# A change to a kernel

A Trainium2 kernel in Tile. Each change is traced through the code before it is run; then its result is given, and at the end why.

## The inputs

From the reference program:

~~~python
D_MODEL = 1024
BATCH = 1
SEQ = 128
DEPTH = 2
DEC_BATCH = 1
DEC_SEQ = 256
PAST_LEN = 128
GRID_W = 64
EPS = 1e-6
NEG_INF = -1e30
ROPE_BASE = 10000.0
BLOCK = 128
WINDOW = 128
HEAD_DIM = 64
RET_HEADS = 4
RET_WIDTH = RET_HEADS * HEAD_DIM
HY_WIDTH = 256
HY_ORDER = 2
HY_BANDS = 8
HY_POS_DIM = 1 + 2 * HY_BANDS
HY_FILTER_HIDDEN = 64
HY_DECAY_SLOW = 3.07
HY_DECAY_FAST = 15.35
GQA_Q_HEADS = 4
GQA_KV_HEADS = 2
GQA_GROUPS = GQA_Q_HEADS // GQA_KV_HEADS
MLA_HEADS = 4
MLA_Q_RANK = 256
MLA_KV_RANK = 128
MLA_NOPE = 64
MLA_ROPE = 32
MLA_V = 64
D_FF = 2816
RET_IN = 4 * RET_WIDTH
HY_IN = (HY_ORDER + 1) * HY_WIDTH
GQA_IN = (GQA_Q_HEADS + 2 * GQA_KV_HEADS) * HEAD_DIM
MLA_IN = MLA_Q_RANK + MLA_KV_RANK + MLA_ROPE
IN_WIDTH = RET_IN + HY_IN + GQA_IN + MLA_IN
MIX_WIDTH = RET_WIDTH + HY_WIDTH + GQA_Q_HEADS * HEAD_DIM + MLA_HEADS * MLA_V
kernel_name = 'hybrid_flow_trunk_ctx_prefix_step'
_first_inputs = setup_inputs
_narrow_inputs = setup_inputs
~~~

The reference program's inputs, by name, type and shape:

~~~text
x_prompt: float32 [1, 128, 1024]
x_sample: float32 [1, 256, 1024]
state_ret: float32 [1, 2, 2, 4, 64, 64]
cache_gqa_k: float32 [1, 2, 2, 128, 64]
cache_gqa_v: float32 [1, 2, 2, 128, 64]
cache_mla_ckv: float32 [1, 2, 128, 128]
cache_mla_krope: float32 [1, 2, 128, 32]
c: float32 [1, 1024]
c_ctx: float32 [1024]
ada_w: float32 [2, 1024, 6144]
ada_b: float32 [2, 6144]
norm_g: float32 [2, 4, 1024]
w_in: float32 [2, 1024, 2720]
ret_decay_logit: float32 [2, 2, 4]
ret_gn_g: float32 [2, 256]
hy_short_w: float32 [2, 3, 768]
hy_short_b: float32 [2, 768]
hy_w1: float32 [2, 17, 64]
hy_b1: float32 [2, 64]
hy_w2: float32 [2, 64, 64]
hy_b2: float32 [2, 64]
hy_w3: float32 [2, 64, 1024]
hy_decay: float32 [2, 2, 256]
hy_bias: float32 [2, 2, 256]
gqa_sink: float32 [2, 4]
mla_q_norm: float32 [2, 256]
mla_kv_norm: float32 [2, 128]
mla_w_uq: float32 [2, 256, 384]
mla_w_uk: float32 [2, 128, 256]
mla_w_uv: float32 [2, 128, 256]
w_out: float32 [2, 1024, 1024]
ffn_w_up: float32 [2, 1024, 5632]
ffn_conv_w: float32 [2, 3, 2816]
ffn_conv_b: float32 [2, 2816]
ffn_w_down: float32 [2, 2816, 1024]
~~~

## The kernel

This version passes the check below. Parts that the changes do not touch are left out, as marked.

~~~python
from contextlib import ExitStack, nullcontext
import numpy as np
import concourse.bass as bass
import concourse.tile as tile
from concourse import mybir
from concourse._compat import with_exitstack
F32 = mybir.dt.float32
F32R = mybir.dt.float32r
BF16 = mybir.dt.bfloat16
I32 = mybir.dt.int32
ACTF = mybir.ActivationFunctionType
ALU = mybir.AluOpType
AX = mybir.AxisListType
PSUM = bass.MemoryType.PSUM
DEPTH = 2
D = 1024
DFF = 2816
NF = DFF // 128
TP = 386
C0 = [0, 130, 258]
T0 = [0, 128, 256]
EPS = 1e-6
GRID_W = 64
START_ORDER = """
Wz Lfz LcT Lfw2 Lcst0 Lfw3 a0 Ldec0 a1 Lcflt Ldec1 Lfbias x0 a2 x1 a3 x2 ab W W W m1 cs y0 k0 W W W W W W W mb
m2 idb g0 g1 y1 W W W W W W W A0 W W W W W W k1 hs u0 F020 F021 w02 F011 w01 F010 F001 v020 w00 v021 u1 A1 sa0
v010 F120 v011 e02 w12 d02 B01 E01 F121 c0 w10 F111 D01 F000 v000 v001 B00 v120 v121 C01 C00 sb0 w11 F110 d00
e12 d12 A2 F100 P0 sa1 E00 v110 R0 p01 p00 v111 v100 S01 N0 q01 S00 sa2 sb2 a4 C02 B11 c2 P2 c1 R2 F101 e11 a5
sb1 za0 zv0 D11 P1 v101 ta0 q00 A3 p02 C10 R1 A4 tv0 N2 N1 a6 A5 p10 B10 za2 A6 a7 za1 A7 ta1 as ta2 wt1 aT
wt0 S10 ct2 vc ct0 C11 ha0 wt2 q10 ct1 ia0 hv0 zv1 la0 S11 K00 ct3 ct4 p11 iv0 s10 ha1 e10 lv0 zv2 ct5 q11 ia1
ha2 tv1 C12 ia2 s11 La1 K10 La2 tv2 K20 S02 K01 K02 hv2 hv1 p12 d10 S12 K11 q12 iv2 iv1 K12 lv2 lv1 K21 s12
# ... lines 32 to 53 stand in the diff
yb0 p0 r0 n0 xb0 xa0
"""
def _rope(n, dim):
    f = np.float32
    rows = np.repeat(np.arange(n // GRID_W, dtype=f), GRID_W)
    cols = np.tile(np.arange(GRID_W, dtype=f), n // GRID_W)
    q = dim // 4
    inv = (f(10000.0) ** (-np.arange(q, dtype=f) / f(q))).astype(f)
    ang = np.concatenate([rows[:, None] * inv, cols[:, None] * inv], axis=-1).astype(f)
    return np.cos(ang.astype(np.float64)), np.sin(ang.astype(np.float64))
def _zfeat(n):
    f = np.float32
    t = np.arange(n, dtype=f) / f(n)
    bands = np.arange(1, 9, dtype=f)
    ang = (f(2.0 * np.pi) * t[:, None] * bands).astype(f).astype(np.float64)
    return np.concatenate([t[:, None].astype(np.float64), np.cos(ang), np.sin(ang)], axis=-1), t
def _consts():
    p = np.arange(128)
    c0, c, cf = {}, {}, {}
    c0["ident"] = np.eye(128)
    perm = np.zeros((128, 128))
    perm[p ^ 32, p] = 1.0
    c["perm"] = perm
    c["iup"] = np.broadcast_to(np.arange(1, 257)[None], (128, 256))
    cos, sin = _rope(256, 64)
    c["rc"] = np.tile(np.concatenate([cos, cos], 1).T, (2, 1))
    c["rs"] = np.tile(np.concatenate([-sin, sin], 1).T, (2, 1))
    cos, sin = _rope(256, 32)
    mt = np.zeros((128, 256))
    mt[64:96] = np.concatenate([cos, cos], 1).T
    mt[96:128] = np.concatenate([-sin, sin], 1).T
    c["mrope"] = mt
    kc = np.concatenate([cos, cos], 1).reshape(2, 128, 32).transpose(1, 0, 2)
    ks = np.concatenate([-sin, sin], 1).reshape(2, 128, 32).transpose(1, 0, 2)
    c["kc"] = kc.reshape(128, 64)
    c["ks"] = ks.reshape(128, 64)
    w256 = (2 * np.arange(256) + 1) * np.pi / 512
    w128 = (2 * np.arange(128) + 1) * np.pi / 256
    a = np.outer(p + 0.5, w256)
    c["fc"] = np.cos(a)
# ... lines 94 to 115 left out
    c0["col"] = col
# ... lines 117 to 119 left out
    c0["addc"] = a3
# ... lines 121 to 130 left out
    return c0, c, cf, {"z": z, "mask": np.concatenate([m0, m1], 1), "lag": np.arange(384)[None, :] - 128 - p[:, None]}
# ... lines 132 to 150 left out
def _layout(i):
    A = {}
    c0, c, cf, ct = _consts()
    A.update({k: v.astype(np.float32) for k, v in ct.items()})
    A["cst0"], coff0 = _cat(c0)
# ... lines 156 to 234 left out
def trunk(ctx: ExitStack, tc: tile.TileContext, A, O, offs, depth=DEPTH):
    nc = tc.nc
    coff0, coff, foff, poff, moff = offs
    V, S, G, T = nc.vector, nc.scalar, nc.gpsimd, nc.tensor
    per = ctx.enter_context(tc.tile_pool(name="per", reuse_waits="tile", bufs=1))
    hm = ctx.enter_context(tc.tile_pool(name="hm", reuse_waits="tile", bufs=6))
    wr = ctx.enter_context(tc.tile_pool(name="wr", bufs=5))
    wh = ctx.enter_context(tc.tile_pool(name="wh", reuse_waits="tile", bufs=3))
    lpp = ctx.enter_context(tc.tile_pool(name="lpp", reuse_waits="tile", bufs=2))
    sm = ctx.enter_context(tc.tile_pool(name="sm", reuse_waits="tile", bufs=4))
# ... lines 245 to 253 left out
    zero8 = per.tile([128, 8], F32, name="zero8")
    V.memset(zero8, 0.0)
    dr = ctx.enter_context(tc.tile_pool(name="dr", reuse_waits="tile", bufs=1, space=bass.MemoryType.DRAM))
    xd = dr.tile([3, 128, D], F32, name="xd")
    gd = dr.tile([4, 2, D], F32, name="gd")
    x = [None] * 3
    def open_x():
        p = tc.tile_pool(name="xp", reuse_waits="tile", bufs=1)
        pool = p.__enter__()
        for t in range(3):
            x[t] = pool.tile([128, D], F32, tag=f"x{t}", name=f"x{t}")
        return p
    def load_x(src, eng, ts=range(3)):
        for t in ts:
            eng.dma_start(out=x[t], in_=src[t])
    def close_x(p, save):
        if save:
            for t in range(3):
                nc.scalar.dma_start(out=xd[t], in_=x[t])
        p.__exit__(None, None, None)
    one = per.tile([128, 34], F32, name="one")
    V.memset(one, 0.0)
    V.memset(one[:, 1:2], 1.0)
    cT = per.tile([128, 8, 2], F32, name="cT")
    cs = per.tile([128, 8, 32], F32, name="cs")
    V.memset(cs, 0.0)
    th0 = per.tile([128, 8, 2], F32, name="th0")
    def silu_c():
        S.activation(out=th0, in_=cT, func=ACTF.Tanh, scale=0.5)
        V.scalar_tensor_tensor(out=th0, in0=th0, scalar=1.0, in1=cT, op0=ALU.add, op1=ALU.mult)
        V.tensor_scalar(cs[:, :, 0:2], th0, 0.5, None, ALU.mult)
    def rstd(ss, n, d):
        b = sm.tile([128, 16], F32, tag="ra", name="ra", bufs=2)[:, 0:n]
        y = sm.tile([128, 16], F32, tag="ry", name="ry", bufs=2)[:, 0:n]
        u = sm.tile([128, 16], F32, tag="ru", name="ru", bufs=2)[:, 0:n]
        S.activation(out=y, in_=ss, func=ACTF.Sqrt, scale=1.0 / d, bias=col(14))
        V.tensor_scalar(b, ss, -0.5 / d, -0.5 * EPS, ALU.mult, ALU.add)
        V.reciprocal(y, y)
        V.tensor_tensor(out=u, in0=y, in1=y, op=ALU.mult)
        V.tensor_tensor(out=u, in0=u, in1=b, op=ALU.mult)
        V.scalar_tensor_tensor(out=y, in0=u, scalar=1.5, in1=y, op0=ALU.add, op1=ALU.mult)
        return y
# ... lines 296 to 301 stand in the diff
    def banks6(name):
        b = [bank("m" if i < 5 else "n", name) for i in range(6)]
        return [b[2 * t:2 * t + 2] for t in range(3)]
    def split(src, hi, lo, eng=None):
        S.copy(hi, src)
        (eng or V).tensor_tensor(out=lo, in0=src, in1=hi, op=ALU.subtract)
    def wraw(src, n=1024):
        raw = wr.tile([128, 1024], F32, tag="raw", name="raw")[:, 0:n]
        nc.sync.dma_start(out=raw, in_=src)
        return raw
    def wparts(n=1024, pool=None, bufs=4):
        kw = {"bufs": bufs} if pool is not None else {}
        return [(pool or wh).tile([128, 1024], F32R, tag=g, name="w" + g, **kw)[:, 0:n] for g in ("hi", "lo")]
    def wsplit(raw, hi, lo, h, eng=None):
        n = raw.shape[1] // 2
        sl = slice(h * n, h * n + n)
        split(raw[:, sl], hi[:, sl], lo[:, sl], eng)
    def wunit(src, n=1024, pool=None, bufs=4, eng=None):
        raw = wraw(src, n)
        hi, lo = wparts(n, pool, bufs)
        for h in range(2):
            wsplit(raw, hi, lo, h, eng)
        return hi, lo
    def mm3(out, ah, al, bh, bl, start, stop):
        T.matmul(out, ah, bh, start=start, stop=False)
        T.matmul(out, ah, bl, start=False, stop=False)
        T.matmul(out, al, bh, start=False, stop=stop)
    class Ada:
        def __init__(self, l, g, places="r" * 16):
            self.l, self.g, self.places = l, g, places
            self.raws, self.ps, self.k0, self.sb = {}, None, 0, None
        def load(self, k):
            rows = self.raws[k] = []
            for c in range(2):
                pool, tag = {"r": (wr, "raw"), "h": (wh, "hi"), "l": (wh, "lo")}[self.places[2 * k + c]]
                raw = pool.tile([128, 1024], F32, tag=tag, name="araw")
                nc.sync.dma_start(out=raw, in_=A["ada"][self.l, 2 * self.g + c, k])
                rows.append(raw)
        def mm(self, k, tag="n", last=7):
            if k == self.k0:
                self.ps = bank(tag, "adaps")
            rows = self.raws.pop(k)
            for j in range(4):
                T.matmul(self.ps[32 * j:32 * j + 32, :], cs[:, k, :], rows[j // 2][:, 512 * (j % 2):512 * (j % 2) + 512],
                         start=(k == self.k0), stop=(k == last))
        def sums(self):
            return lpp.tile([128, 512], F32, tag="sb", name="sb", bufs=1)
        def hold(self, k0):
            self.sb, self.k0 = self.sums(), k0
            V.tensor_copy(self.sb, self.ps)
        def load_end(self):
            l, g = self.l, self.g
            if g:
                self.bg = wr.tile([128, 1024], F32, tag="raw", name="abg")
                nc.sync.dma_start(out=self.bg, in_=A["adag"][l, g])
            else:
                self.bg = sm.tile([128, 6, 4, 2], F32, tag="abv", name="abv", bufs=1)
                nc.sync.dma_start(out=self.bg, in_=A["adav"][l])
        def end(self):
            if self.sb is not None:
                V.tensor_tensor(out=self.sb, in0=self.ps, in1=self.sb, op=ALU.add)
# ... lines 363 to 366 left out
            if self.g:
                ab, ag = self.bg[:, 0:512], self.bg[:, 512:1024]
                V.scalar_tensor_tensor(out=sb, in0=src, scalar=cc("addc", self.g, self.g + 1), in1=ab, op0=ALU.add, op1=ALU.add)
# ... lines 370 to 377 left out
        def vec(self, out):
            l, g, bg = self.l, self.g, self.bg
            tp = self.tp[:, :, :, 0:2]
            vec = lpp.tile([128, 4, 4, 2], F32, tag=f"vec{g}", name=f"vec{g}")
            for j in range(4):
                if g:
                    V.tensor_copy(vec[:, j], tp[:, j])
                else:
                    V.tensor_tensor(out=vec[:, j], in0=tp[:, j], in1=bg[:, j], op=ALU.add)
            if g:
                gate_rows(self.sb, 0 if g == 1 else 2, 2 * (l % 2) + g - 1)
            else:
                V.scalar_tensor_tensor(out=vec[:, 2:4], in0=vec[:, 2:4], scalar=1.0, in1=bg[:, 4:6], op0=ALU.add, op1=ALU.mult)
            out[l, g] = vec
    def ada(a, out, k1=8, part=False):
        for k in range(a.k0, k1):
            a.load(k)
            a.mm(k, last=k1 - 1)
            if k < k1 - 1:
                yield
        if part:
            a.hold(k1)
        else:
            a.load_end()
            a.end()
            a.columns()
            a.vec(out)
        yield
    def ada_last(a, out):
        a.columns()
        a.vec(out)
        yield
    class AdaV(Ada):
        def __init__(self, l, g, pool):
            super().__init__(l, g)
            self.pool = pool
        def sums(self):
            return self.pool.tile([128, 512], F32, tag="avs", name="avs")
        def rows(self, out):
            acc = self.pool.tile([128, 2, 2, 1024], F32, tag="avc", name="avc")
            for k in range(8):
# ... lines 419 to 430 stand in the diff
            for v in range(2):
                for j in range(4):
                    T.matmul(ps[32 * j:32 * j + 32, :], one[:, 1 - v:33 - v], acc[:, v, j // 2, 512 * (j % 2):512 * (j % 2) + 512],
                             start=(v == 0), stop=(v == 1))
            self.end()
            self.columns(ps)
            self.vec(out)
            yield
    def gate_rows(sb, j0, slot):
        for r in range(2):
            for h in range(2):
                q = 32 * (j0 + h) + r
                nc.scalar.dma_start(out=gd[slot, r:r + 1, 512 * h:512 * h + 512], in_=sb[q:q + 1, :])
    def gate_tiles(ggp):
        return [ggp.tile([128, D], F32, tag="gg", name="gg", bufs=2) for _ in range(2)]
    def gate_load(gg, slot, r):
        nc.sync.dma_start(out=gg[r], in_=gd[slot, r:r + 1, :].to_broadcast([128, D]))
    def load_lp(l):
        t = lpp.tile([128, A["lp"].shape[2]], F32, tag="lp", name="lp")
        nc.sync.dma_start(out=t, in_=A["lp"][l])
        def get(name, a=0, b=None):
            o, w = poff[name]
            return t[:, o + a:o + (w if b is None else b)]
        return t, get
    def lp_tables(t, get):
        fh = lpp.tile([128, NF, 4], F32, tag="ffh", name="ffh")
        V.tensor_scalar(fh.rearrange("p f t -> p (f t)"), get("ffc"), 0.5, None, ALU.mult)
        lg = get("lg")
        W = lg.shape[1]
        e = sm.tile([128, W], F32, tag="lge", name="lge", bufs=1)
        s = sm.tile([128, W], F32, tag="lgs", name="lgs", bufs=1)
        s2 = sm.tile([128, W], F32, tag="lgs2", name="lgs2", bufs=1)
        pol = sm.tile([128, W], F32, tag="lgp", name="lgp", bufs=1)
        lgt = lpp.tile([128, W], F32, tag="lgt", name="lgt")
        S.activation(out=e, in_=lg, func=ACTF.Abs)
        S.activation(out=e, in_=e, func=ACTF.Exp, scale=-1.0)
        V.tensor_scalar(s, e, 2.0, None, ALU.add)
        V.reciprocal(s, s)
        V.tensor_tensor(out=s, in0=e, in1=s, op=ALU.mult)
        V.tensor_tensor(out=s2, in0=s, in1=s, op=ALU.mult)
        V.tensor_scalar(pol, s2, 2.0 / 19, 2.0 / 17, ALU.mult, ALU.add)
        for d in (15, 13, 11, 9, 7, 5, 3, 1):
            V.tensor_tensor(out=pol, in0=pol, in1=s2, op=ALU.mult)
            V.tensor_scalar(pol, pol, 2.0 / d, None, ALU.add)
        V.tensor_tensor(out=pol, in0=pol, in1=s, op=ALU.mult)
        V.scalar_tensor_tensor(out=lgt, in0=lg, scalar=0.0, in1=pol, op0=ALU.min, op1=ALU.subtract)
        return get, fh, lgt
    def rettab(lgt, tmp, lag):
        nlg = sm.tile([128, 12], F32, tag="nlg", name="nlg", bufs=1)
        V.tensor_scalar(nlg, lgt, -1.0, None, ALU.mult)
        tab = per.tile([128, 4, 384], F32, tag="tab", name="tab")
        for h in range(4):
# ... lines 483 to 485 left out
            V.tensor_tensor(out=tab[:, h], in0=tab[:, h], in1=t2, op=ALU.add)
            S.activation(out=tab[:, h], in_=tab[:, h], func=ACTF.Exp)
            V.tensor_tensor(out=tab[:, h, 128:256], in0=tab[:, h, 128:256], in1=ident, op=ALU.add)
        kd = per.tile([128, 4, 2], F32, tag="kd", name="kd")
        S.activation(out=kd[:, :, 0], in_=lgt[:, 0:4], func=ACTF.Exp, scale=col(12))
        S.activation(out=kd[:, :, 1], in_=lgt[:, 4:8], func=ACTF.Exp, scale=col(13))
        return tab, kd, lgt
    def filter_steps(fp, st, sps):
        fz = fp.tile([18, 640], F32, tag="fz", name="fz")
        w2 = fp.tile([128, 128], F32, tag="fw2", name="fw2")
        wh3 = wh.tile([128, 1024], F32R, tag="hi", name="wh3")
# ... lines 497 to 514 left out
        def arg(j):
            a = fp.tile([128, 384], F32, tag="sna", name="sna")
            k = fp.tile([128, 384], F32, tag="snk", name="snk")
            V.tensor_scalar(k, bk[j], float(1 / (2 * np.pi)), 12582912.0, ALU.mult, ALU.add)
            V.tensor_scalar(k, k, 12582912.0, None, ALU.subtract)
            V.scalar_tensor_tensor(out=a, in0=k, scalar=-6.28125, in1=bk[j], op0=ALU.mult, op1=ALU.add)
            V.scalar_tensor_tensor(out=a, in0=k, scalar=-(2 * np.pi - 6.28125), in1=a, op0=ALU.mult, op1=ALU.add)
            V.tensor_scalar(a, a, 3.1415925, -3.1415925, ALU.min, ALU.max)
            hid["a"] = a
        def sine(j):
            if j:
                hid["hi"] = fp.tile([128, 384], F32R, tag="hhi", name="hhi")
                S.activation(out=hid["hi"], in_=hid["a"], func=ACTF.Sin)
            hid[j] = fp.tile([128, 384], F32, tag=f"h{j}", name=f"h{j}")
            S.activation(out=hid[j], in_=hid["a"], func=ACTF.Sin)
# ... lines 530 to 532 left out
        def magnitude(l):
            S.activation(out=dec[:, l], in_=dec[:, l], func=ACTF.Abs)
        def window(l, t):
            wnd[l, t] = fp.tile([128, 512], F32, tag="wnd", name="wnd", bufs=3)
            S.activation(out=wnd[l, t], in_=dec[:, l], func=ACTF.Exp, scale=col(t))
# ... lines 538 to 549 left out
        st["g0"], st["g1"], st["hs"] = (lambda: upper3(0)), (lambda: upper3(1)), hidden
# ... lines 551 to 554 left out
        def lag_zero(l, t):
            V.tensor_tensor(out=f[l, t][0:1, :, 0], in0=f[l, t][0:1, :, 0],
                            in1=bias[:, l].rearrange("p (o c) -> p o c", o=2), op=ALU.add)
        def pair(l, t, d, eng):
            p, nm, op = ((ge, "ge", ALU.add), (go, "go", ALU.subtract))[d]
# ... lines 560 to 570 left out
        def spec_c(l, b):
            j = 3 + 3 * b
            sp[l, b] = sps[l][:, b] if sps[l] is not None else fp.tile([128, 2, 512], F32, tag="spl", name="spl", bufs=2)
            for i in range(2):
                S.activation(out=sp[l, b][:, i], in_=bk["s", l, b, 0], func=ACTF.Copy, scale=col(j + i))
        def spec_s(l, b):
            j = 4 + 3 * b
            for i in range(2):
                V.scalar_tensor_tensor(out=sp[l, b][:, i], in0=bk["s", l, b, 1], scalar=col(j + i), in1=sp[l, b][:, i],
                                       op0=ALU.mult, op1=ALU.add)
# ... lines 581 to 603 left out
    def half_tiles(name, pads):
        t = []
        for _ in range(2):
            a = hm.tile([128, 4, TP], F32R, tag="hm", name=name)
            if pads:
                G.tensor_copy(a[:, :, 128:130], zero8.rearrange("p (a b) -> p a b", a=4))
# ... lines 610 to 613 left out
        hi, lo = (a[0], b[0]), (a[1], b[1])
# ... lines 615 to 617 left out
    def root_steps(np_, st, src, sq, pre, root, prep, newton, nq):
        b = sm.tile([128, 2], F32, tag="rb", name="rb", bufs=6)
        y = sm.tile([128, 2], F32, tag="rz", name="rz", bufs=6)
        sx = sm.tile([128, 2], F32, tag="sx", name="sx", bufs=6)
        def square(h):
            jk = np_.tile([128, 512], BF16, tag="sqj", name="sqj", bufs=nq)
            S.activation(out=jk, in_=src[h], func=ACTF.Square, accum_out=sx[:, h:h + 1])
        def half():
            S.activation(out=b[:, 0:1], in_=sx[:, 0:1], func=ACTF.Identity, scale=1.0 / D, bias=col(14))
        def sqrt():
            S.activation(out=y[:, 0:1], in_=sx[:, 1:2], func=ACTF.Sqrt, scale=1.0 / D, bias=b[:, 0:1])
        def minus_half():
            V.tensor_scalar(b[:, 1:2], b[:, 0:1], -0.5, None, ALU.mult)
            V.scalar_tensor_tensor(out=b[:, 1:2], in0=sx[:, 1:2], scalar=-0.5 / D, in1=b[:, 1:2], op0=ALU.mult, op1=ALU.add)
        def step():
            V.reciprocal(y[:, 0:1], y[:, 0:1])
            V.scalar_tensor_tensor(out=y[:, 1:2], in0=y[:, 0:1], scalar=b[:, 1:2], in1=y[:, 0:1], op0=ALU.mult, op1=ALU.mult)
            V.scalar_tensor_tensor(out=y[:, 0:1], in0=y[:, 1:2], scalar=1.5, in1=y[:, 0:1], op0=ALU.add, op1=ALU.mult)
# ... lines 636 to 638 left out
    def post_steps(st, np_, t, acc, gg, nb, last=False):
# ... lines 640 to 642 left out
        def gate(h):
            tmp[h] = np_.tile([128, 512], F32, tag="yn", name="yn", bufs=4)
            V.tensor_tensor(out=tmp[h], in0=acc[t][h], in1=g[h], op=ALU.mult)
        rs = root_steps(np_, st, acc[t], "q", "b", "r", "p", "n", nb[0])
        def resid(h):
            V.scalar_tensor_tensor(out=xh[h], in0=tmp[h], scalar=rs, in1=xh[h], op0=ALU.mult, op1=ALU.add)
# ... lines 649 to 651 left out
    def pre_steps(st, np_, t, ht, vsc, gsc, vsh, gsh, tag, nb):
# ... lines 653 to 657 left out
        def normed(hf):
# ... lines 659 to 661 left out
            else:
                S.activation(out=xn[hf], in_=xh[hf], func=ACTF.Copy, scale=rs)
# ... lines 664 to 667 left out
        def modulate(hf):
            hh[hf] = np_.tile([128, 4, 128], F32, tag="hf", name="hf", bufs=nb[2])
            for kk in range(4):
                a, b = vsc()[:, gsc + hf, kk, r:r + 1], vsh()[:, gsh + hf, kk, r:r + 1]
                p = ps[hf][:, 128 * kk:128 * kk + 128]
                if hf:
                    st["endv"] = V.tensor_scalar(hh[hf][:, kk], p, a, b, ALU.mult, ALU.add)
                else:
                    S.activation(out=hh[hf][:, kk], in_=p, func=ACTF.Identity, scale=a, bias=b)
        def upper(hf):
            st["end"] = S.copy(ht[2][hf][:, :, cs_], hh[hf])
        def lower(hf, eng=G):
# ... lines 680 to 683 left out
    def in_order(order, steps, more):
        for n in order.split():
            (more[n] if n in more else steps[int(n[-1])][n[:-1]])()
# ... lines 687 to 694 left out
    def fm_mm(w, hi, lo):
        wh_, wl_ = w
        ps = bank("a", "fmps")
        for k in range(8):
            sl = slice(128 * k, 128 * k + 128)
            mm3(ps[:, 0:TP], wh_[:, sl], wl_[:, sl], hi[k], lo[k], k == 0, k == 7)
        return ps
    class TokProj:
        def __init__(self, l, key, n, ht):
            self.l, self.key, self.n, self.hi, self.lo = l, key, n, ht[0], ht[1]
            self.us, self.acc, self.raws = {}, {}, {}
# ... lines 706 to 709 left out
        def raw(self, c):
# ... lines 711 to 716 left out
        def part(self, c, ts):
            n = self.n
            wh_, wl_ = self.us[c]
            for t in ts:
                if t not in self.acc:
                    self.acc[t] = bank("m", "tma")
                cs_ = slice(C0[t], C0[t] + 128)
                for kk in range(2):
                    k = 2 * c + kk
                    sl = slice(n * kk, n * kk + n)
                    T.matmul(self.acc[t][:, 0:n], self.hi[k][:, cs_], wh_[:, sl], start=(k == 0), stop=False)
                    T.matmul(self.acc[t][:, 0:n], self.hi[k][:, cs_], wl_[:, sl], start=False, stop=False)
                    T.matmul(self.acc[t][:, 0:n], self.lo[k][:, cs_], wh_[:, sl], start=False, stop=(k == 7))
        def out(self, dst):
            for t in range(3):
                end = S.copy(dst[:, t, 0:self.n], self.acc[t][:, 0:self.n])
# ... lines 733 to 741 left out
    def attend(mx, my, score, nk, scale, sink, vals, k0, u):
        sc = [bank("m", "sc") for _ in range(4)]
        mxv = sm.tile([128, 4], F32, tag="mxv", name="mxv")
        for h in range(4):
            score(sc[h], h)
            V.tensor_reduce(out=mxv[:, h:h + 1], in_=sc[h][:, 0:nk], op=ALU.max, axis=AX.X)
        negm = sm.tile([128, 4], F32, tag="negm", name="negm")
        ssum = sm.tile([128, 4], F32, tag="ssum", name="ssum")
# ... lines 750 to 753 left out
        for h in range(4):
            S.activation(out=P[h], in_=sc[h][:, 0:nk], func=ACTF.Exp, bias=negm[:, h:h + 1], scale=scale,
                         accum_out=ssum[:, h:h + 1])
        if sink is not None:
            es = sm.tile([128, 4], F32, tag="es", name="es")
            V.tensor_tensor(out=es, in0=sink, in1=negm, op=ALU.add)
            S.activation(out=es, in_=es, func=ACTF.Exp)
            V.tensor_tensor(out=ssum, in0=ssum, in1=es, op=ALU.add)
        rc = sm.tile([128, 4], F32, tag="rc", name="rc")
        V.reciprocal(rc, ssum)
        n = nk // 128
        for hp in range(2):
# ... lines 766 to 777 left out
            a, b = mix_tiles(k0 + hp)
            split(ps[:, 0:128], a[:, T0[u]:T0[u] + 128], b[:, T0[u]:T0[u] + 128])
    def mla(l, mx, my, M, tmb, tma, acc):
# ... lines 781 to 794 left out
        V.tensor_tensor(out=tmp[:, :, 0:16], in0=kraw[:, 1:3, 16:32], in1=ksv[:, :, 0:16], op=ALU.mult)
        V.tensor_tensor(out=tmp[:, :, 16:32], in0=kraw[:, 1:3, 0:16], in1=ksv[:, :, 16:32], op=ALU.mult)
        V.tensor_tensor(out=kr[:, 1:3, 64:96], in0=kraw[:, 1:3], in1=kcv, op=ALU.mult)
        V.tensor_tensor(out=kr[:, 1:3, 64:96], in0=kr[:, 1:3, 64:96], in1=tmp, op=ALU.add)
        yield
        ss = sm.tile([128, 6], F32, tag="mss", name="mss")
        junk = my.tile([128, 256], F32, tag="k1", name="junk", bufs=2)
        for t in range(3):
            V.tensor_copy(tmb[:, t], acc[t][:, 0:384])
            S.activation(out=junk, in_=tmb[:, t, 0:256], func=ACTF.Square, accum_out=ss[:, t:t + 1])
            S.activation(out=junk[:, 0:128], in_=tmb[:, t, 256:384], func=ACTF.Square, accum_out=ss[:, 3 + t:4 + t])
# ... lines 806 to 846 left out
        for h in range(4):
# ... lines 848 to 851 left out
            rt = my.tile([128, 256], F32, tag="k1", name="mrt", bufs=2)
            V.tensor_tensor(out=rt[64:96], in0=ps[96:128, 128:384], in1=mr[96:128], op=ALU.mult)
            V.tensor_tensor(out=mq[64:96, h, 128:384], in0=ps[64:96, 128:384], in1=mr[64:96], op=ALU.mult)
            V.tensor_tensor(out=mq[64:96, h, 128:384], in0=mq[64:96, h, 128:384], in1=rt[64:96], op=ALU.add)
        yield
        scale = 96.0 ** -0.5
        for u in (1, 2, 0):
            def score(ps, h):
                k0, k1 = (384, 512) if u == 0 else (0, 384)
                T.matmul(ps[:, 0:k1 - k0], mq[:, h, T0[u]:T0[u] + 128], mk[:, h, k0:k1], start=True, stop=True)
            attend(mx, my, score, 128 if u == 0 else 384, scale, None,
                   lambda k, h: mv[:, 3 if u == 0 else k, 64 * h:64 * h + 64], 6, u)
    def gqa(l, mx, my, mt, M, hi, lo, tma, sink, ws):
        kf = my.tile([128, 514], F32, tag="mq", name="gkf")
        gqk = mx.tile([128, 4, 514], F32R, tag="gqk", name="gqk")
# ... lines 867 to 874 left out
        for u in (2, 0, 1):
            ps = fm_mm(ws.pop(0), hi, lo) if ws else fm_proj(l, u, hi, lo)
            fm = kf if u == 2 else mx.tile([128, TP], F32, tag="w15", name="gfm", bufs=11)
            S.activation(out=fm[:, 0:TP], in_=ps[:, 0:TP], func=ACTF.Copy, scale=1.0 if u == 2 else 0.125)
            sw = bank("m", "gsw")
            T.matmul(sw[:, 0:256], cc("perm"), fm[:, 130:386], start=True, stop=True)
            tmp = my.tile([128, 256], F32, tag="k1", name="grt", bufs=2)
# ... lines 882 to 889 left out
            V.tensor_tensor(out=fm[:, 130:386], in0=fm[:, 130:386], in1=tmp, op=ALU.add)
# ... lines 891 to 898 left out
        qs = mt.tile([128, 4, TP], F32R, tag="mw", name="gqs")
# ... lines 900 to 907 left out
        for u in (1, 2, 0):
            def score(ps, h):
                q, g = qs[:, h, C0[u]:C0[u] + 128], h // 2
                k0, n = (0, 128) if u == 0 else (130, 384)
                T.matmul(ps[:, 0:n], q, kh[:, g, k0:k0 + n], start=True, stop=False)
                T.matmul(ps[:, 0:n], q, kl[:, g, k0:k0 + n], start=False, stop=(u == 0))
# ... lines 914 to 922 left out
    def hyena(l, mx, my, P_, sp, hi, lo):
# ... lines 924 to 926 left out
        for j in (4, 5, 0, 1, 2, 3):
            ps = fm_proj(l, 3 + j, hi, lo)
            o = P_("hyc", 4 * j, 4 * j + 4)
            cv = mx.tile([128, TP], F32, tag="w15", name="cv", bufs=11)
            S.activation(out=cv, in_=ps[:, 0:TP], func=ACTF.Identity, scale=o[:, 1:2], bias=o[:, 3:4])
            V.scalar_tensor_tensor(out=cv[:, 1:TP], in0=ps[:, 0:TP - 1], scalar=o[:, 0:1], in1=cv[:, 1:TP], op0=ALU.mult, op1=ALU.add)
            V.scalar_tensor_tensor(out=cv[:, 0:TP - 1], in0=ps[:, 1:TP], scalar=o[:, 2:3], in1=cv[:, 0:TP - 1], op0=ALU.mult, op1=ALU.add)
# ... lines 934 to 938 left out
            if j >= 4:
                V.tensor_tensor(out=fo[:, 0], in0=cv[:, 258:386], in1=cv[:, 130:258][:, ::-1], op=ALU.add)
# ... lines 941 to 950 left out
        for o in range(2):
# ... lines 952 to 959 left out
            for (re, im, sl) in ((R.rearrange("p (b c) -> p b c", b=2), I.rearrange("p (b c) -> p b c", b=2), slice(0, 2)),
# ... lines 961 to 970 left out
                G.tensor_tensor(out=Y[:, sl, 1], in0=Y[:, sl, 1], in1=t2, op=ALU.add)
            if o == 0:
# ... lines 973 to 979 left out
                bs = my.tile([128, 256], F32, tag="k1", name="hbs", bufs=2)
# ... lines 981 to 983 left out
                V.tensor_tensor(out=z[:, 1], in0=AB[:, 0:256], in1=bs, op=ALU.add)
# ... lines 985 to 987 left out
                V.tensor_tensor(out=ut[:, 1], in0=z[:, 0], in1=z[:, 1], op=ALU.add)
                V.tensor_tensor(out=ut[:, 2], in0=z[:, 0], in1=z[:, 1], op=ALU.subtract)
            else:
                for c in range(2):
# ... lines 992 to 1003 left out
                    V.tensor_tensor(out=d[:, 1], in0=F_[:, 0:128], in1=bs, op=ALU.add)
# ... lines 1005 to 1010 left out
    def retention(l, mx, mt, M, P_, rt, hi, lo, tma):
# ... lines 1012 to 1017 left out
        for src, dst, n in ((v4, vcn.rearrange("p t (h e) -> p t h e", h=4), 12), (s0, s0c.rearrange("p (a e) -> p a e", a=4), 4)):
            mu = sm.tile([128, 12], F32, tag="rmu", name="rmu", bufs=1)[:, 0:n]
            m = mu.rearrange("p (t h) -> p t h", t=3) if n == 12 else mu
            V.tensor_reduce(out=m, in_=src, op=ALU.add, axis=AX.X)
            V.tensor_scalar(mu, mu, 1.0 / 64, None, ALU.mult)
            V.tensor_tensor(out=dst, in0=src, in1=m.unsqueeze(3 if n == 12 else 2).to_broadcast(list(dst.shape)), op=ALU.subtract)
        gnh = sm.tile([128, 2], F32, tag="rgn", name="rgn", bufs=1)
        V.tensor_scalar(gnh, P_("gn"), 0.5, None, ALU.mult)
        q, k, sg = [], [], []
        for j in range(6):
            ps = fm_proj(l, 9 + j, hi, lo)
            f = mx.tile([128, TP], F32, tag="w15", name=f"rf{j}", bufs=11)
            if j < 4:
                S.activation(out=f, in_=ps[:, 0:TP], func=ACTF.Copy, scale=1.0 if j < 2 else 0.125)
                (q if j < 2 else k).append(f)
            else:
                th = mx.tile([128, TP], F32, tag="w15", name="rth", bufs=11)
                S.activation(out=f, in_=ps[:, 0:TP], func=ACTF.Copy, scale=gnh[:, j - 4:j - 3])
                S.activation(out=th, in_=ps[:, 0:TP], func=ACTF.Tanh, scale=0.5)
                V.scalar_tensor_tensor(out=f, in0=th, scalar=1.0, in1=f, op0=ALU.add, op1=ALU.mult)
                sg.append(f)
        yield
        pack = mx.tile([128, 2048], F32, tag="gqk", name="rpack")
# ... lines 1041 to 1044 left out
        for pr in range(2):
            for dr in range(2):
                S.activation(out=qd[:, pr, dr], in_=cc("iup")[:, ::1 - 2 * dr], func=ACTF.Exp,
# ... lines 1048 to 1066 left out
        W0 = []
# ... lines 1068 to 1073 left out
        for b in range(2):
            W0.append(own[:, 1024 + 256 * b:1280 + 256 * b].rearrange("p (a c) -> p a c", a=2))
            V.tensor_tensor(out=W0[b], in0=pc[b][:, 0:256].rearrange("p (a c) -> p a c", a=2), in1=tabs[:, :, b, 128:256], op=ALU.mult)
# ... lines 1077 to 1079 left out
        for pr in range(2):
            sc = [bank("a", "rsc") for _ in range(2)]
            W = [mx.tile([128, 2, 256], F32, tag="PT", name="rW", bufs=3) for _ in range(2)]
            for j in range(2):
                for b in range(2):
                    r = slice(64 * b, 64 * b + 64)
                    T.matmul(sc[b][:, 256 * j:256 * j + 256], k[pr][r, C0[1 + j]:C0[1 + j] + 128], q[pr][r, 130:386], start=True, stop=True)
            for b in range(2):
                for j in range(2):
                    V.tensor_tensor(out=W[b][:, j], in0=sc[b][:, 256 * j:256 * j + 256],
# ... lines 1090 to 1092 left out
            for b in range(2):
                T.matmul(o[64 * b:64 * b + 64, 0:128], vcn[:, 0, hs[b]], W0[b][:, pr], start=True, stop=True)
# ... lines 1095 to 1102 left out
            S.activation(out=sq, in_=o[:, 0:384], func=ACTF.Square)
            for t in range(3):
                T.matmul(o[:, 384 + 2 * t:386 + 2 * t], sq[:, 128 * t:128 * t + 128], cc("two"), start=True, stop=True)
            outs.append((o, y, rstd(o[:, 384:390], 6, 64)))
        for pr in range(2):
            o, y, rs = outs[pr]
            rb = bank("a", "rrb")
            for t in range(3):
                for b in range(2):
                    T.matmul(rb[64 * b:64 * b + 64, 128 * t:128 * t + 128], rs[:, 2 * t + b:2 * t + b + 1].to_broadcast([128, 64]),
                             ident, start=True, stop=True)
            for x0, x1, g0 in ((0, 128, 0), (128, 384, 130)):
                V.tensor_tensor(out=y[:, x0:x1], in0=rb[:, x0:x1], in1=sg[pr][:, g0:g0 + x1 - x0], op=ALU.mult)
            V.tensor_tensor(out=y, in0=o[:, 0:384], in1=y, op=ALU.mult)
            a, b_ = mix_tiles(pr)
            split(y, a[:, 0:384], b_[:, 0:384])
    def down_step(acc, w, a, offs_, first, last, ts=(0, 1, 2), halves_=(0, 1)):
        wh_, wl_ = w
        ah, al = a
        for t in ts:
            cs_ = slice(offs_[t], offs_[t] + 128)
            for h in halves_:
                hs = slice(512 * h, 512 * h + 512)
                T.matmul(acc[t][h], ah[:, cs_], wh_[:, hs], start=first, stop=False)
                T.matmul(acc[t][h], ah[:, cs_], wl_[:, hs], start=False, stop=False)
                T.matmul(acc[t][h], al[:, cs_], wh_[:, hs], start=False, stop=last)
    def up_mm(ps, w, ht, a, b, ks=range(8), first=True, last=True):
        for j, k in enumerate(ks):
            sl = slice(128 * k, 128 * k + 128)
            mm3(ps[:, a:b], w[0][:, sl], w[1][:, sl], ht[0][k][:, a:b], ht[1][k][:, a:b],
                first and j == 0, last and j == len(ks) - 1)
    def gate_act(fx, ps, f, fh):
        c = fx.tile([128, TP], F32, tag="fc", name="fc", bufs=2)
        th = fx.tile([128, TP], F32, tag="fth", name="fth")
        S.activation(out=c, in_=ps[:, 0:TP], func=ACTF.Identity, scale=fh[:, f, 1:2], bias=fh[:, f, 3:4])
        V.scalar_tensor_tensor(out=c[:, 1:TP], in0=ps[:, 0:TP - 1], scalar=fh[:, f, 0:1], in1=c[:, 1:TP], op0=ALU.mult, op1=ALU.add)
        V.scalar_tensor_tensor(out=c[:, 0:TP - 1], in0=ps[:, 1:TP], scalar=fh[:, f, 2:3], in1=c[:, 0:TP - 1], op0=ALU.mult, op1=ALU.add)
        S.activation(out=th, in_=c, func=ACTF.Tanh)
        V.scalar_tensor_tensor(out=c, in0=th, scalar=1.0, in1=c, op0=ALU.add, op1=ALU.mult)
        return c
    identb = per.tile([128, 128], BF16, name="identb")
# ... lines 1144 to 1149 stand in the diff
    def idle():
        ps = bank("a", "wps")
        for _ in range(8):
            T.matmul(ps[:, 0:128], identb, identb, start=True, stop=True)
    sd = dr.tile([DEPTH, 128, 3, 2, 512], F32, name="sd")
    with tc.tile_pool(name="fp", bufs=1) as fp:
        sps = [per.tile([128, 3, 2, 512], F32, tag="spec", name="spec")]
        sps += [None] * (depth - 1)
        xp = open_x()
        with tc.tile_pool(name="pn", bufs=2) as np_:
            more, steps = {}, [{} for _ in range(3)]
            filter_steps(fp, more, sps)
            ht = ht_tiles()
            a0 = Ada(0, 0, "hlhlrrrrrhlhlrrr")
            pj = TokProj(0, "wta", 416, ht)
            wz = fp.tile([128, 512], BF16, tag="wz", name="wz")
            def warm():
                wp = bank("m", "wps")
                for _ in range(1):
                    T.matmul(wp, wz[:, 0:128], wz, start=True, stop=True)
            more["W"] = warm
            more["Lcst0"] = lambda: nc.sync.dma_start(out=cst0, in_=A["cst0"])
            more["LcT"] = lambda: nc.sync.dma_start(out=cT, in_=A["cT"])
            more["cs"] = silu_c
            more["Wz"] = lambda: V.memset(wz, 0.0)
            more["idb"] = lambda: V.tensor_copy(identb, ident)
            for t in range(3):
                more[f"x{t}"] = lambda t=t: load_x(A["x"], nc.sync, (t,))
            for k in range(8):
                more[f"a{k}"] = lambda k=k: a0.load(k)
                more[f"A{k}"] = lambda k=k: a0.mm(k)
            for c in range(3):
                more[f"wt{c}"] = lambda c=c: pj.raw(c)
                for t in range(3):
                    more[f"K{c}{t}"] = lambda c=c, t=t: pj.part(c, (t,))
                for h in range(2):
                    more[f"ct{2 * c + h}"] = lambda c=c, h=h: pj.cut(c, h)
            more["ab"] = a0.load_end
            more["as"] = a0.end
            more["aT"] = a0.columns
            more["vc"] = lambda: a0.vec(vecs)
            for t in range(3):
                pre_steps(steps[t], np_, t, ht, lambda: vecs[0, 0], 2, lambda: vecs[0, 0], 0, "m", (2, 2, 2))
            with tc.manual_schedule(engines=CORE | {mybir.EngineType.SP, mybir.EngineType.Pool}):
                in_order(START_ORDER, steps, more)
        sp = sps[0]
        close_x(xp, False)
    for l in range(depth):
        hi, lo = ht[0:2]
# ... lines 1199 to 1201 left out
        with ExitStack() as ph:
# ... lines 1203 to 1205 left out
            mwt = mt.tile([128, 4 * TP], F32, tag="mw", name="mw")
# ... lines 1207 to 1209 left out
            mx = ph.enter_context(tc.tile_pool(name="mx", reuse_waits="tile", bufs=1))
# ... lines 1211 to 1218 left out
            ml = mla(l, mx, my, M, tmb, tma, wb.acc)
            gq = gqa(l, mx, my, mt, M, hi, lo, tma, lambda: get("sink"), us)
            with tc.manual_schedule(engines=CORE | {mybir.EngineType.SP}):
                wa.raw(3)
                for c in range(4):
                    wb.raw(c)
# ... lines 1225 to 1255 left out
                end = V.tensor_copy(zero8, zero8)
            if l == 0:
                mkf = hm.tile([128, 256], F32, tag="hm", name="mkf")
                nc.sync.dma_start(out=mkf, in_=A["mask"])
                with tc.issue_after(end.ins):
# ... lines 1261 to 1281 left out
            gg = gate_tiles(wq)
            b6 = [bank("m" if i < 5 else "n", "acc") for i in range(6)]
            acc = [b6[0:2], [b6[2], b6[5]], b6[3:5]]
            with tc.manual_schedule(engines={mybir.EngineType.SP}):
                early = [(wunit(A["wout"][l, k]), mixout[k]) for k in (6, 7, 4)]
                for ts in ((0, 1), (2,)):
                    for j, e in enumerate(early):
                        down_step(acc, *e, T0, j == 0, False, ts)
                ws = [(wunit(A["wout"][l, k]), mixout[k]) for k in (5, 2, 3)]
                ws += [(wunit(A["wout"][l, k], 1024, wq), mixout[k]) for k in (0, 1)]
                up_w = [wunit(A["wup"][l, u], 1024, wq) for u in (0, NF)]
                for r in range(2):
                    gate_load(gg, 2 * (l % 2), r)
        vec1, vec2 = vecs[l, 1], vecs[l, 2]
        xp = open_x()
        load_x(xd if l else A["x"], nc.sync)
        with ExitStack() as ph:
            np_ = ph.enter_context(tc.tile_pool(name="pn2", reuse_waits="tile", bufs=2))
            ht = ht_tiles()
            steps, more = [{} for _ in range(3)], {}
            first = {}
            def out_part(t, h):
                if h == 0:
                    for j in range(3):
                        down_step(acc, *ws[j], T0, False, False, (t,))
                for j in range(3, 5):
                    down_step(acc, *ws[j], T0, False, j == 4, (t,), (h,))
            for t in range(3):
                post_steps(steps[t], np_, t, acc, gg, (2, 4, 4))
                pre_steps(steps[t], np_, t, ht, lambda: vec2, 0, lambda: vec1, 2, "m", (2, 4, 4))
                steps[t]["ma"], steps[t]["mb"] = (lambda t=t: out_part(t, 0)), (lambda t=t: out_part(t, 1))
            def up_part(n, w, a, b, q):
                if n not in first:
                    first[n] = bank("m", n + "ps")
                up_mm(first[n], w, ht, a, b, range(4 - 4 * q, 8 - 4 * q), q == 0, q == 1)
            up_cut = 258 if l + 1 < depth else 130
            for n, w in zip("gu", up_w):
                for q in range(2):
                    more[f"{n}{q}"] = lambda n=n, w=w, q=q: up_part(n, w, 0, up_cut, q)
# ... lines 1321 to 1326 stand in the diff
                    more[f"L{k}"] = lambda k=k: a.load(k)
                    more[f"A{k}"] = lambda k=k: a.mm(k, "a", KO - 1)
                more["hold"] = lambda: a.hold(KO)
            with tc.manual_schedule(engines=CORE):
                in_order(OUT_ORDER if l + 1 < depth else OUT_LAST_ORDER, steps, more)
        wqc.__exit__(None, None, None)
        with ExitStack() as ph:
            fx = ph.enter_context(tc.tile_pool(name="fx", reuse_waits="tile", bufs=1))
            act, wd = {}, {}
            avc = tc.tile_pool(name="av", reuse_waits="tile", bufs=1, side="right")
            av = avc.__enter__()
            nexts = iter([])
            if l + 1 < depth:
                nexts = (s for g in (0, 2) for s in AdaV(l + 1, g, av).rows(vecs))
            for f in range(NF):
                late = tc.issue_after(steps[2]["end"].ins) if f < 2 else nullcontext()
                if f == 0:
                    wg, wu = up_w
                else:
                    with late:
                        wg, wu = wunit(A["wup"][l, f]), wunit(A["wup"][l, NF + f])
                if f == 0:
                    pg, pu = first["g"], first["u"]
                    c = gate_act(fx, pg, f, fh)
                else:
                    pg, pu = bank("a", "gps"), bank("a", "ups")
                    up_mm(pg, wg, ht, 0, TP)
                    c = gate_act(fx, pg, f, fh)
                    if f == 1:
                        acc = banks6("facc")
# ... lines 1357 to 1363 stand in the diff
                act[f] = (ah, al)
                with late if f == 0 else nullcontext():
                    wd[f] = wunit(A["wdn"][l, f], 1024, fx, STAG)
                if f > 2 and f not in (4, 5):
                    next(nexts, None)
                    next(nexts, None)
                if f == NF - 1:
                    sqrt_table(c[:, 0:1])
                if l + 1 < depth:
                    if f == 4:
                        sp = per.tile([128, 3, 2, 512], F32, tag="spec", name="spec")
                        nc.sync.dma_start(out=sp, in_=sd[l + 1])
                        lps = lp_tables(*load_lp(l + 1))
                        rt = retention_tables(lps[2], av, tag="avr", bufs=2)
            run(nexts)
            avc.__exit__(None, None, None)
            np_ = ph.enter_context(tc.tile_pool(name="pn3", reuse_waits="tile", bufs=2))
            gg = gate_tiles(np_)
            for r in range(2):
                gate_load(gg, 2 * (l % 2) + 1, r)
            last = l == depth - 1
            steps, more = [{} for _ in range(3)], {}
            if not last:
                vec0 = vecs[l + 1, 0]
                ht = ht_tiles()
                pj = TokProj(l + 1, "wta", 416, ht)
                for c in range(3):
                    pj.load(c)
            def ffn_part(t, h):
                for f in range(NF - STAG, NF):
                    down_step(acc, wd[f], act[f], C0, False, f == NF - 1, (t,), (h,))
            for t in range(3):
                post_steps(steps[t], np_, t, acc, gg, (1, 3, 2), last)
                if not last:
                    pre_steps(steps[t], np_, t, ht, lambda: vec0, 2, lambda: vec0, 0, "a", (1, 3, 2))
                    steps[t]["k"] = lambda t=t: [pj.part(c, (t,)) for c in range(3)]
                steps[t]["ma"], steps[t]["mb"] = (lambda t=t: ffn_part(t, 0)), (lambda t=t: ffn_part(t, 1))
            if not last:
                a1 = ahead[l + 1, 1]
                for k in range(8 - KO):
                    more[f"L{k}"] = lambda k=k: a1.load(k + KO)
                    more[f"A{k}"] = lambda k=k: a1.mm(k + KO, "m")
                more["as"] = lambda: (a1.load_end(), a1.end())
                more["W0"] = idle
            with tc.manual_schedule(engines=CORE):
                in_order(END_ORDER if last else FFN_ORDER, steps, more)
# ... lines 1410 to 1435 left out
~~~

## The check

Each version is built for the chip and then run in the instruction-level simulator with its race detector on. The run must end, and the outputs must be finite and agree with the reference within bounds. A version can fail by a data race, a semaphore race, a deadlock, NaN or inf, wrong values, a read of memory that it has not written, or a refusal by the build. The simulator fills memory that was never written with NaN and refuses most reads of bytes that still belong to an earlier tile. Tile gives a tile its slot at its first write; tiles of one tag take their slots in the order in which the code first writes them, while other ready work may be reordered; a deadlock over slots is found when the kernel is built.

## Change 1, to the kernel above

~~~diff
--- before.py
+++ after.py
@@ -32,22 +32,22 @@
 K22 q02
 """
 OUT_ORDER = """
-ma0 ya0 mb0 qa0 qb0 b0 r0 yb0 p0 n0 xa0 xb0 sb0 sa0 ma1 c0 qa1 b1 ya1 mb1 P0 qb1 yb1 p1 R0 r1 n1 L0 xa1 xb1
-sa1 c1 sb1 R1 N0 zv0 P1 ma2 za0 L1 tv0 N1 qa2 b2 mb2 ta0 zv1 za1 hv0 qb2 yb2 tv1 iv0 lv0 r2 p2 hv1 ha0 L2 ta1
-n2 iv1 L3 ya2 A0 ia0 lv1 ha1 xa2 xb2 sa2 A1 sb2 c2 A2 R2 u0 P2 N2 zv2 g0 ia1 za2 la0 A3 tv2 hv2 ta2 iv2 la1 g1
-ha2 lv2 ia2 W0 u1 U0 hold la2  G0 G1 U1
+ma0 ya0 mb0 qa0 qb0 b0 r0 yb0 p0 n0 xa0 xb0 sb0 sa0 ma1 c0 qa1 b1 ya1 mb1 P0 qb1 yb1 p1 R0 r1 n1 L0 xa1 xb1 sa1
+c1 sb1 R1 N0 zv0 P1 ma2 za0 L1 tv0 N1 qa2 b2 mb2 ta0 zv1 za1 hv0 qb2 yb2 tv1 iv0 lv0 r2 p2 hv1 ha0 L2 ta1 n2 iv1
+L3 ya2 A0 ia0 Lv1 ha1 xa2 xb2 sa2 A1 sb2 c2 A2 R2 u0 P2 N2 zv2 g0 ia1 za2 la0 A3 tv2 hv2 ta2 iv2 La1 g1 ha2 Lv2
+ia2 th W0 u1 U0 hold La2 G0 G1 U1
 """
 OUT_LAST_ORDER = """
-ma0 qa0 ya0 mb0 b0 qb0 ma1 r0 p0 n0 yb0 xa0 sa0 xb0 sb0 c0 P0 R0 mb1 qa1 b1 N0 zv0 ya1 qb1 tv0 r1 ma2 yb1 p1
-n1 za0 xa1 xb1 mb2 hv0 sa1 c1 sb1 R1 P1 N1 qa2 iv0 b2 qb2 zv1 tv1 ya2 yb2 r2 W0 za1 p2 ta0 n2 W1 xb2 ha0 sb2
-xa2 lv0 hv1 sa2 c2 R2 W2 P2 ia0 N2 za2 iv1 u0 zv2 ta1 g0 ha1 tv2 ta2 la0 g1 hv2 u1 iv2 lv1 ia1 ha2 lv2 la1 ia2
-la2 G0 W3 U0 U1 G1
+ma0 qa0 ya0 mb0 b0 qb0 ma1 r0 p0 n0 yb0 xa0 sa0 xb0 sb0 c0 P0 R0 mb1 qa1 b1 N0 zv0 ya1 qb1 tv0 r1 ma2 yb1 p1 n1
+za0 xa1 xb1 mb2 hv0 sa1 c1 sb1 R1 P1 N1 qa2 iv0 b2 qb2 zv1 tv1 ya2 yb2 r2 W0 za1 p2 ta0 n2 W1 xb2 ha0 sb2 xa2
+lv0 hv1 sa2 c2 R2 W2 P2 ia0 N2 za2 iv1 u0 zv2 ta1 g0 ha1 tv2 ta2 la0 g1 hv2 u1 iv2 Lv1 ia1 ha2 Lv2 La1 ia2 th
+La2 G0 W3 U0 U1 G1
 """
 FFN_ORDER = """
-ma0 L0 qa0 ya0 mb0 b0 qb0 yb0 ma1 r0 p0 n0 mb1 xa0 sa0 xb0 c0 sb0 ya1 R0 P0 qa1 N0 yb1 qb1 b1 r1 ma2 zv0 za0
-p1 A0 n1 tv0 ta0 mb2 xa1 qa2 sa1 ya2 b2 xb1 hv0 c1 sb1 P1 ha0 L1 R1 N1 A1 ia0 qb2 la0 zv1 tv1 za1 L2 r2 ta1 p2
-iv0 yb2 n2 xa2 xb2 lv0 ha1 sa2 sb2 c2 R2 A2 hv1 ia1 P2 iv1 N2 la1 k0 zv2 za2 tv2 ta2 ha2 hv2 iv2 ia2 L3 A3 lv1
- k1 W0 lv2 la2 k2 as
+ma0 L0 qa0 ya0 mb0 b0 qb0 yb0 ma1 r0 p0 n0 mb1 xa0 sa0 xb0 c0 sb0 ya1 R0 P0 qa1 N0 yb1 qb1 b1 r1 ma2 zv0 za0 p1
+A0 n1 tv0 ta0 mb2 xa1 qa2 sa1 ya2 b2 xb1 hv0 c1 sb1 P1 ha0 L1 R1 N1 A1 ia0 qb2 la0 zv1 tv1 za1 L2 r2 ta1 p2 iv0
+yb2 n2 xa2 xb2 lv0 ha1 sa2 sb2 c2 R2 A2 hv1 ia1 P2 iv1 N2 k0 zv2 La1 Lv1 za2 tv2 ta2 ha2 hv2 iv2 ia2 L3 A3 k1 W0
+Lv2 La2 k2 as
 """
 END_ORDER = """
 ma1 qa1 b1 mb1 qb1 ya1 r1 yb1 ma2 p1 mb2 n1 qa2 b2 qb2 ma0 xb1 mb0 xa1 r2 ya2 p2 qa0 n2 b0 yb2 xa2 qb0 ya0 xb2
@@ -296,6 +296,9 @@
     def sqrt_table(after):
         y = sm.tile([128, 1], F32, tag="sqt", name="sqt")
         S.activation(out=y, in_=after, func=ACTF.Sqrt, scale=0.0, bias=col(14))
+    def tanh_table():
+        y = sm.tile([128, 1], F32, tag="sqt", name="tht")
+        S.activation(out=y, in_=zero8[:, 0:1], func=ACTF.Tanh)
     def bank(tag="a", name="bk"):
         kw = {"bufs": 1} if tag == "n" else {}
         return (pa if tag == "a" else pm).tile([128, 512], F32, tag=tag, name=name, **kw)
@@ -419,12 +422,14 @@
                 for c in range(2):
                     raw = self.pool.tile([128, 1024], F32, tag="avr", name="avr", bufs=2)
                     nc.sync.dma_start(out=raw, in_=A["ada"][self.l, 2 * self.g + c, k])
-                    for v in range(2):
-                        sc = cs[:, k, v:v + 1]
-                        if k == 0:
-                            V.tensor_scalar(acc[:, v, c], raw, sc, None, ALU.mult)
-                        else:
-                            V.scalar_tensor_tensor(out=acc[:, v, c], in0=raw, scalar=sc, in1=acc[:, v, c], op0=ALU.mult, op1=ALU.add)
+                    with tc.issue_after(unit[0].ins):
+                        for v in range(2):
+                            sc = cs[:, k, v:v + 1]
+                            if k == 0:
+                                V.tensor_scalar(acc[:, v, c], raw, sc, None, ALU.mult)
+                            else:
+                                V.scalar_tensor_tensor(out=acc[:, v, c], in0=raw, scalar=sc, in1=acc[:, v, c], op0=ALU.mult,
+                                                       op1=ALU.add)
                     yield
             self.load_end()
             ps = self.ps = bank("a", "avps")
@@ -1144,6 +1149,7 @@
     maskb = per.tile([128, 256], BF16, name="maskb")
     STAG = 4
     KO = 4
+    unit = [None]
     side = [iter(()), 0]
     CORE = {mybir.EngineType.PE, mybir.EngineType.DVE, mybir.EngineType.Activation}
     vecs, ahead = {}, {}
@@ -1321,6 +1327,7 @@
                     more[f"{n.upper()}{q}"] = lambda n=n, w=w, q=q: up_part(n, w, up_cut, TP, q)
             for j in range(12):
                 more[f"W{j}"] = idle
+            more["th"] = tanh_table
             if l + 1 < depth:
                 a = ahead[l + 1, 1] = Ada(l + 1, 1, "rrrhlhlh" + "r" * 8)
                 for k in range(KO):
@@ -1357,7 +1364,7 @@
                     if f <= NF - STAG:
                         down_step(acc, wd[f - 1], act[f - 1], C0, f == 1, False)
                     up_mm(pu, wu, ht, 0, TP)
-                V.tensor_tensor(out=c, in0=pu[:, 0:TP], in1=c, op=ALU.mult)
+                unit[0] = V.tensor_tensor(out=c, in0=pu[:, 0:TP], in1=c, op=ALU.mult)
                 ah = fx.tile([128, TP], F32R, tag="fah", name="fah", bufs=STAG)
                 al = fx.tile([128, TP], F32R, tag="fal", name="fal", bufs=STAG)
                 split(c, ah, al)
~~~

### Trace

**Step 1. Hunks in order.**
- (a) `OUT_ORDER`: `lv1 la1 lv2 la2` become `Lv1 La1 Lv2 La2`, and `th` is added after `ia2`.
- (b) `OUT_LAST_ORDER`: the same four names change, and `th` is added.
- (c) `FFN_ORDER`: the same four names change. `La1` moves behind `k0 zv2`, and `Lv1` moves from behind `A3` to before `za2`.
- (d) New `tanh_table`: a `sm` tile of tag `sqt`, reading `zero8[:, 0:1]`.
- (e) `AdaV.rows`: the DVE accumulations go inside `tc.issue_after(unit[0].ins)`.
- (f) `unit = [None]`.
- (g) `more["th"] = tanh_table`.
- (h) `unit[0] = V.tensor_tensor(... pu ..., c ...)`.

**Step 2. Do the new tokens resolve?** `in_order` runs `(more[n] if n in more else steps[int(n[-1])][n[:-1]])()`. `La1` gives `steps[1]["La"]`, and `Lv1` gives `steps[1]["Lv"]`. The `more` keys with an L are `L0` to `L3`, so nothing shadows them. `La` is already used by the passing `START_ORDER` (`La1`, `La2`). `Lv` is used by no printed order before the change. `lower(hf, eng=G)` takes an engine, and the registrations lie in left-out lines 680 to 683. A missing `Lv` key would be a Python error at build. The printed lines neither show nor refute it, so this stays a residual risk. What follows takes `L` as the same subtraction on the Vector engine.

**Step 3. Is the subtraction legal there?** `lower` reads `hh[hf]`, an F32 SBUF tile, and the high-part tile, and writes the low part as F32R. The body is left out. `split` does the same kind of operation with `(eng or V).tensor_tensor(... op=ALU.subtract)` into F32R tiles. All of these tiles have 128 partitions, so both SBUF inputs start in quadrant 0, and the Trainium skill's hang condition for inputs in different quadrants is not met.

**Step 4. Does pinning to DVE create a slot cycle?** DVE is in `CORE`, so its order is now the string's order, whereas Pool was free. The tile at stake is `hf`, with `bufs=nb[2]`.

In FFN, `pre_steps(..., (1, 3, 2))` gives 2 slots. The modulates occur as hv0, ha0, ha1, hv1, ha2, hv2.
- ha1 takes hv0's or ha0's slot, whichever is free first. The readers ia0, la0, iv0 and lv0 all precede it (`lv0 ha1`).
- hv1 needs the other of these two slots, whose readers are earlier too.
- ha2 needs ha1's slot, read by ia1 and La1. The new string has `ia1 P2 iv1 N2 k0 zv2 La1 Lv1 za2 tv2 ta2 ha2 hv2`, so both precede it.
- hv2 needs hv1's slot, read by iv1 and Lv1, both before it.

Had `Lv1` stayed behind `A3`, hv2 on DVE would have waited on a later DVE instruction. The move removes exactly that cycle. Lv2 and La2 come last, with no later `hf` tile.

**Step 5. The same question in OUT, with 4 slots.** The order is hv0, hv1, ha0, ha1, hv2, ha2.
- hv2, the fifth, needs hv0's slot, read by iv0 and lv0, both early.
- ha2, the sixth, needs hv1's slot. `Lv1` stands directly before `ha1`, well ahead.

In OUT_LAST the order is hv0, ha0, hv1, ha1, hv2, ha2. The fifth needs hv0's slot. The sixth needs ha0's slot: ia0 and la0 precede it, and Lv1 precedes it too (`iv2 Lv1 ia1 ha2`). No pinned instruction waits on one behind it.

**Step 6. Are low parts written before their matmuls?** `u0`/`g0` use `range(4, 8)`, the half-1 planes. `u1`/`g1` use 0 to 3.
- OUT has `up_cut` 258, so lower-case parts cover tiles 0 and 1. `Lv1` precedes `u0` and `g0`, and `la0` and `La1` precede `g1` and `u1`.
- Capitals cover tile 2. `Lv2` precedes `U0`, and `La2` precedes `G0 G1 U1`. G0 needs Lv2, which is earlier.
- OUT_LAST has `up_cut` 130. `lv0` precedes `u0 g0`, and `la0` precedes `g1 u1`. The capitals come after Lv1, Lv2, La1 and La2.
- In FFN, `k0` needs only la0 and lv0, both before it. `k1` follows La1 and Lv1, and `k2` follows Lv2 and La2.

Each token also follows its upper copy: `iv1 ... Lv1`, `iv2 ... La1 g1 ha2 Lv2`, `ia1 ... La1`, `ia2 ... La2`. In OUT_LAST, `Lv1 ia1` is preceded by iv1. No token is lost or doubled.

**Step 7. Neighbours on DVE.** In FFN, `zv2 La1 Lv1 za2`: La1 waits on the ACT upper copy ia1, which precedes zv2 and za2 in the string, so this wait points backward. PE's k0 needs nothing from La1. In OUT, `hold La2`: hold reads `self.ps` of A0 to A3, already issued on PE, and La2 waits for ia2. Both waits point backward.

**Step 8. `th`.** It is stored in `more` outside the `if l + 1 < depth`, so OUT_LAST finds it as well. The tile is `[128, 1]` F32 of tag `sqt`, the same shape as `sqrt_table`'s, in `sm` with `bufs=4`. Its only accessor is its write, so the slot comes free. Is `zero8` written? `V.memset(zero8, 0.0)` is at the top, and the later `V.tensor_copy(zero8, zero8)` is ordered by Tile's tracking. Tanh(0) is finite and unread. As for tables, the scalar-engine page of the Trainium skill says the back end places a load before every activation that needs one, so a Sqrt after it still gets its set.

**Step 9. `unit[0]` in the generator.** Is it None when first used? `nexts` advances only under `if f > 2 and f not in (4, 5)`, first at f = 3. `unit[0] = V.tensor_tensor` ran at f = 0, 1, 2 and 3. The return value has `.ins`, as `end = V.tensor_copy(...)` used with `end.ins` shows. The `with` closes before `yield`, so the context never stays open across the main loop's instructions. At f = 3, k = 0 with c = 0 and 1 is issued. Trips f = 6 to 21 make 32 more advances, 34 in all for two groups of 17 pieces. `run(nexts)` takes any rest with unit of f = 21.

**Step 10. Can the new edges close a cycle?** Each goes from an earlier traced DVE instruction to a later one. The accumulation needs `raw` of `avr` (2 slots), whose earlier readers are earlier accumulations. `unit[f]` needs `pu` and `c`, whose weights `wg, wu` are traced before it and do not wait on later `avr` tiles. The retention tables at f = 4 share tag `avr`, and their tiles follow those of f = 3 in code order. Data dependencies on `acc` are unchanged, because a NoSync edge only adds order on one engine.

**Step 11. Weighing.** The arithmetic is unchanged, and orders only move forward of their readers. The riskiest access is `Lv1` pinned on DVE with two `hf` slots in FFN, closed by `La1 Lv1 za2 tv2 ta2 ha2 hv2`. What remains open is the unseen registration of `Lv` and the left-out body of `lower`. The forecast is a pass, with a deadlock or build refusal as the lesser chance.

Verdict before the run: it passes the check (chance of passing: 85 in 100).

### Result

The version passed the check. It also gave the right result on a Trainium2 chip.

## Why change 1 passed

A near version deadlocked:

~~~text
DeadlockException: Deadlock detected!
Tile whi_5942 (needed by I-5944, InstTensorCopy from kernel.py::309) is waiting for a slot of tag 'hi' of pool 'wh' (bufs=3); all of that tag's slots are held by whi_5524, whi_5532, whi_5540.
Tile rpack_7369 (needed by I-7370, InstActivation from kernel.py::1052) is waiting for a slot of tag 'gqk' of pool 'mx' (bufs=1); all of that tag's slots are held by gqk_5978.
Tile hf_5840 (needed by I-5841, InstTensorScalarPtr from kernel.py::679) is waiting for a slot of tag 'hf' (without tag= or offset=, a tile's tag is its name) of pool 'pn3' (bufs=2); all of that tag's slots are held by hf_5789, hf_5835.
[cut]
~~~

From that version to this one:

~~~diff
--- before.py
+++ after.py
@@ -47,5 +47,5 @@
 ma0 L0 qa0 ya0 mb0 b0 qb0 yb0 ma1 r0 p0 n0 mb1 xa0 sa0 xb0 c0 sb0 ya1 R0 P0 qa1 N0 yb1 qb1 b1 r1 ma2 zv0 za0 p1
 A0 n1 tv0 ta0 mb2 xa1 qa2 sa1 ya2 b2 xb1 hv0 c1 sb1 P1 ha0 L1 R1 N1 A1 ia0 qb2 la0 zv1 tv1 za1 L2 r2 ta1 p2 iv0
-yb2 n2 xa2 xb2 lv0 ha1 sa2 sb2 c2 R2 A2 hv1 ia1 P2 iv1 N2 La1 k0 zv2 za2 tv2 ta2 ha2 hv2 iv2 ia2 L3 A3 Lv1 k1 W0
+yb2 n2 xa2 xb2 lv0 ha1 sa2 sb2 c2 R2 A2 hv1 ia1 P2 iv1 N2 k0 zv2 La1 Lv1 za2 tv2 ta2 ha2 hv2 iv2 ia2 L3 A3 k1 W0
 Lv2 La2 k2 as
 """
~~~

The place most easily broken is the `hf` tag in the FFN phase. `pre_steps(..., (1, 3, 2))` gives it two slots, and the writes run hv0, ha0, ha1, hv1, ha2, hv2. So hv2 takes hv1's slot and must follow `Lv1`, the reader of hv1's tile.

`modulate` writes the v half with `V.tensor_scalar`. `L` presumably puts the low-part subtraction on Vector too (registration left out). That engine is in `CORE`, so the string fixes its order. This version has `La1 Lv1 za2 tv2 ta2 ha2 hv2`: the reader comes first.

The near version had `ha2 hv2 iv2 ia2 L3 A3 Lv1`. There hv2 waits for a slot that only a later instruction of its own queue can free. The message shows this: hf_5840, needed by an `InstTensorScalarPtr`, waits on tag 'hf' of pool 'pn3' (bufs=2), held by hf_5789 and hf_5835. These are likely the tiles of hv1 and ha2. The waits on 'hi' and 'gqk' are likely later work stuck behind it.

The deciding rule is that slots follow first writes in code order, and a scheduled engine keeps its string order. It comes from the stated Tile behaviour and the code, and the message confirms it. Before the change the token was `lv1`, which presumably called `lower` with its default `eng=G` (registration left out). Pool is not in that block's `CORE`, so its place in the string did not hold up Vector.

The trace in hindsight. Step 4 decided it. It listed the six `hf` writes over two slots and said that `Lv1` left behind `A3` would make hv2 wait on a later DVE instruction, which the near version's message bears out.

Recounted: four slots in OUT, and 34 advances (2 at f = 3, 32 for f = 6 to 21) against two groups of 17.

Steps 2 and 3 rested on left-out lines, the registration of `Lv` and the body of `lower`. The pass shows that the key exists and that the build accepts the operation. That `L` means Vector was a guess, which the deadlock supports. The NoSync edges of step 10 closed no cycle in the run.

To carry over. When a reader of a rotating tile moves from a free engine to one whose order is fixed by hand, list the tag's first writes against its `bufs`. Check that each slot's last reader stands before the write that reuses the slot on that engine.
